# A change to a kernel

A Trainium2 kernel in Tile. Each change is traced through the code before it is run; then its result is given, and at the end why.

## The inputs

From the reference program:

~~~python
D_MODEL = 1024
BATCH = 1
SEQ = 1024
DEPTH = 1
N_META = 16
SSD_HEAD_DIM = 64
SSD_INNER = D_MODEL
SSD_HEADS = SSD_INNER // SSD_HEAD_DIM
SSD_GROUPS = 2
SSD_STATE = 128
SSD_CONV = 4
CHUNK = 128
SB_HEAD_DIM = 64
SB_WIDTH = D_MODEL
SB_HEADS = SB_WIDTH // SB_HEAD_DIM
Q_BLOCK = 128
MIX_WIDTH = SSD_INNER + SB_WIDTH
D_FF = 256 * ((8 * D_MODEL // 3 + 255) // 256)
FFN_CONV = 3
EPS = 1e-6
XBC_WIDTH = SSD_INNER + 2 * SSD_GROUPS * SSD_STATE
OFF_Z = 0
OFF_XBC = OFF_Z + SSD_INNER
OFF_DT = OFF_XBC + XBC_WIDTH
OFF_Q = OFF_DT + SSD_HEADS
OFF_K = OFF_Q + SB_WIDTH
OFF_V = OFF_K + SB_WIDTH
IN_COLS = OFF_V + SB_WIDTH
kernel_name = "hymba_ssd_stickbreaking_convffn_layer"
_drawn_inputs = setup_inputs
def setup_inputs(seed: int = 0) -> dict:
    key = jax.random.key(seed)
    ks = jax.random.split(key, 20)
    f32 = jnp.float32
    def gain(k, n):
        return 1.0 + 0.05 * jax.random.normal(k, (DEPTH, n), f32)
    dt0 = jnp.exp(jax.random.uniform(ks[5], (DEPTH, SSD_HEADS), f32,
                                     math.log(1e-3), math.log(1e-1)))
    dt_bias = dt0 + jnp.log(-jnp.expm1(-dt0))
    return {
        "x": jax.random.normal(ks[0], (BATCH, SEQ, D_MODEL), f32),
        "meta_tokens": jax.random.normal(ks[1], (N_META, D_MODEL), f32),
        "mix_pre_g": gain(ks[2], D_MODEL),
        "w_in": jax.random.normal(ks[3], (DEPTH, D_MODEL, IN_COLS), f32) * D_MODEL ** -0.5,
        "ssd_conv_w": jax.random.normal(ks[4], (DEPTH, SSD_CONV, XBC_WIDTH), f32) * SSD_CONV ** -0.5,
        "ssd_conv_b": 0.01 * jax.random.normal(ks[6], (DEPTH, XBC_WIDTH), f32),
        "ssd_dt_bias": dt_bias,
        "ssd_a_log": jnp.log(jax.random.uniform(ks[7], (DEPTH, SSD_HEADS), f32, 1.0, 16.0)),
        "ssd_d": 1.0 + 0.1 * jax.random.normal(ks[8], (DEPTH, SSD_HEADS), f32),
        "ssd_norm_g": gain(ks[9], SSD_INNER),
        "sb_norm_g": gain(ks[10], SB_WIDTH),
        "w_out": jax.random.normal(ks[11], (DEPTH, MIX_WIDTH, D_MODEL), f32) * MIX_WIDTH ** -0.5,
        "mix_post_g": gain(ks[12], D_MODEL),
        "ffn_pre_g": gain(ks[13], D_MODEL),
        "w_up": jax.random.normal(ks[14], (DEPTH, D_MODEL, 2 * D_FF), f32) * D_MODEL ** -0.5,
        "ffn_conv_w": jax.random.normal(ks[15], (DEPTH, FFN_CONV, D_FF), f32) * FFN_CONV ** -0.5,
        "ffn_conv_b": 0.01 * jax.random.normal(ks[16], (DEPTH, D_FF), f32),
        "w_down": jax.random.normal(ks[17], (DEPTH, D_FF, D_MODEL), f32) * D_FF ** -0.5,
        "ffn_post_g": gain(ks[18], D_MODEL),
    }
def setup_inputs(seed=0):
    import zlib
    import numpy as np
    out = dict(_drawn_inputs(seed))
    spreads = {}
    factors = {'ssd_conv_b': 6.711, 'ffn_conv_b': 8.0}
    for name, (base, spread) in spreads.items():
        noise = np.random.default_rng([zlib.crc32(name.encode()), seed]).standard_normal(out[name].shape)
        drawn = base * np.exp(spread * noise) if base else spread * noise
        out[name] = __import__('jax').numpy.asarray(drawn.astype(out[name].dtype))
    for name, factor in factors.items():
        out[name] = (out[name] * factor).astype(out[name].dtype)
    return out
~~~

## The kernel

This version passes the check below. Parts that the changes do not touch are left out, as marked.

~~~python
import itertools
from contextlib import ExitStack
import concourse.bass as bass
import concourse.tile as tile
from concourse import mybir
from concourse.masks import make_identity
from concourse._compat import with_exitstack
F32 = mybir.dt.float32
F32R = mybir.dt.float32r
BF16 = mybir.dt.bfloat16
AF = mybir.ActivationFunctionType
ALU = mybir.AluOpType
PSUM = bass.MemoryType.PSUM
DRAM = bass.MemoryType.DRAM
P = 128
D = 1024
KB = D // P
T = 1024
NM = 16
L = NM + T
# ... lines 21 to 24 left out
NT = T // P
XB = 12
EPS = 1e-6
NEG = -1.0e30
QSCALE = 0.125
TH = L // 2
CQ = TH // 2
QC = [(h, c) for h in range(2) for c in (0, CQ)]
QH = [QC[0], QC[2], QC[3], QC[1]]
NA = (NT + 1) * 16
# ... lines 35 to 41 stand in the diff
OFF22 = 34
FOFF = {"b21": 8, "b22": 40, "t4": 24, "t1": 48, "t2": 40, "t3": 40}
ORDERED = {mybir.EngineType.PE, mybir.EngineType.DVE, mybir.EngineType.Activation, mybir.EngineType.Pool}
SPEC = {1: ("a11", "b11", "A", True), 6: ("s2", "t2", "X", True), 5: ("s1", "t1", "Y", True),
        7: ("s3", "t3", "X", False), 2: ("a12", "b21", "A", False), 3: ("s4", "b22", "Y", False),
        4: ("a22", "t4", "X", False)}
DOWN = [(1, "a11", "b11"), (2, "a12", "b21"), (6, "s2", "t2"), (5, "s1", "b11"), (3, "s4", "b22"), (7, "s3", "b12"),
# ... lines 49 to 58 left out
def tile_layer(ctx: ExitStack, tc: tile.TileContext, x, meta, rows, parts,
               w_z, w_xbc, w_dt, w_q, w_k, w_v, w_out, w_up, w_down, out):
    nc = tc.nc
    mm = nc.tensor.matmul
    cp = ctx.enter_context(tc.tile_pool(name="const", bufs=1, side="left"))
    wp = ctx.enter_context(tc.tile_pool(name="weights", bufs=2, side="left"))
    dr = ctx.enter_context(tc.tile_pool(name="dram", bufs=1, space=DRAM))
# ... lines 66 to 68 left out
    def psum_stage(nm):
        if stage[0] is not None:
            stage[0][0].close()
        st = ExitStack()
        stage[0] = (st, st.enter_context(tc.tile_pool(name=nm, bufs=1, space=PSUM)))
    def psum_mm(name):
        return ps[0].tile([P, 512], F32, tag="mm", name=name, bufs=ps[1])
# ... lines 76 to 121 left out
    sq = const([P, L], F32, "sq")
# ... lines 123 to 127 left out
    xdd = [dr.tile([4, P, L], F32, name=f"xdd{g}", tag=f"xdd{g}") for g in range(2)]
    mixd = [dr.tile([P, D], F32, name=f"mixd{t}", tag=f"mixd{t}") for t in range(NT)]
    halod = [dr.tile([2, D], F32, name=f"halod{n}", tag=f"halod{n}") for n in range(3)]
    zd = [dr.tile([4, P, L], F32, name=f"zd{g}", tag=f"zd{g}") for g in range(2)]
# ... lines 132 to 137 left out
    def run(steps, n=None):
        for _ in steps if n is None else zip(range(n), steps):
            pass
# ... lines 141 to 150 left out
    def split_w(raw, nm, hl=None):
        h, l = hl or pair_w(nm)
        nc.scalar.activation(h, raw, AF.Copy)
        nc.gpsimd.tensor_tensor(l, raw, h.bitcast(F32), op=ALU.subtract)
        return [(h[:, s], l[:, s]) for s in (slice(0, 4), slice(4, 8))]
    LO4, HI4 = slice(0, 4), slice(4, 8)
    def load_w(src, name):
        raw = wp.tile([P, KB, P], F32, tag="wraw", name=f"wr_{name}")
        hi = wp.tile([P, KB, P], F32R, tag="whi", name=f"wh_{name}", bufs=WB)
# ... lines 160 to 162 left out
        nc.gpsimd.tensor_tensor(lo, raw, hi.bitcast(F32), op=ALU.subtract)
# ... lines 164 to 167 left out
    xp = xpool.enter_context(tc.tile_pool(name="xn", bufs=1, side="left"))
    tq = tpool.enter_context(tc.tile_pool(name="xt", bufs=1, side="left"))
# ... lines 170 to 174 left out
    def plain_steps(w, evac, name, halves_=False, skip=0, qs=None):
        hi, lo = w
        for half, c in qs or QH:
            s = skip if half == 0 and c == 0 else 0
            acc = psum_mm(f"pj_{name}_{half}_{c}")
            for k in range(KB):
                if halves_ and k and k % halves_ == 0:
                    yield 0
                xh, xl = xo[f"b{1 + k // 4}{1 + half}"]
                for j, (a, b) in enumerate(((hi, xh), (hi, xl), (lo, xh))):
                    mm(acc[:, :CQ - s], a[:, k, :], b[:, k % 4, c + s:c + CQ],
                       start=(k == 0 and j == 0), stop=(k == KB - 1 and j == 2))
            evac(acc, half * TH + c + s, CQ - s)
            yield 1
    sa_stack, head = ExitStack(), ExitStack()
    sr = sa_stack.enter_context(tc.tile_pool(name="craw", bufs=4, side="right"))
    def raw_tile(nm, zero=False):
        raw = sr.tile([P, L + 3], F32, tag="cr", name=f"craw_{nm}", bufs=4)
# ... lines 193 to 195 left out
    def conv_chain(nm, w, halves_=4):
        raw = raw_tile(nm, True)
        def ev(acc, c0, n):
            nc.scalar.activation(raw[:, 3 + c0:3 + c0 + n], acc[:, :n], AF.Copy)
        return raw, plain_steps(w, ev, nm, halves_)
    dtT = sq[:32]
    def dt_steps(hl):
        for half, c in QH:
            acc = psum_mm(f"pj_dt_{half}_{c}")
            for i in range(2 * KB):
                j, k = (i // KB, i % KB) if half == 0 and c == 0 else (i % 2, i // 2)
                mm(acc[:32, :CQ], hl[:, k, :], xo[f"b{1 + k // 4}{1 + half}"][j][:, k % 4, c:c + CQ],
                   start=i == 0, stop=i == 2 * KB - 1)
            nc.vector.tensor_copy(dtT[:, half * TH + c:half * TH + c + CQ], acc[:32, :CQ])
            yield
# ... lines 211 to 213 left out
        eng.tensor_tensor(l, raw, h.bitcast(F32), op=ALU.subtract)
        return hl
    class Duo:
        def __init__(self, i, nm, srcs, after, zero=False):
# ... lines 218 to 246 left out
        def view(self, jj, half):
            return self.raw[jj][:, 3 + half * TH:3 + (half + 1) * TH].rearrange("p (a n) -> p a n", n=CQ)
        def product(self, n):
# ... lines 250 to 254 left out
            for c in range(2):
                for k in range(4):
                    for j, (u, v) in enumerate(((hi, xh_), (hi, xl_), (lo, xh_))):
                        mm(acc[:, c, :CQ], u[:, k, :], v[:, k, c * CQ:(c + 1) * CQ],
# ... lines 259 to 263 left out
            src = acc[:, :, :CQ]
# ... lines 265 to 272 left out
    with tc.tile_pool(name="pre", bufs=3, side="right") as pre:
# ... lines 274 to 279 left out
            raw = wp.tile([P, KB, P], F32, tag="wraw", name=f"wr_{name}")
# ... lines 281 to 288 left out
        raw_dt = wp.tile([P, KB, 16], F32, tag="wraw", name="wr_dt")
# ... lines 290 to 313 left out
        def turn_x(i):
            t0, nr = spans[i]
            tps = []
            for hf in range(2):
                tp = (psum_tp, psum_z, psum_sd)[(2 * i + hf) % 3](f"xtp{i}_{hf}")
# ... lines 319 to 326 left out
            for a, e in cuts:
                half = a // TH
                c = (slice(None), slice(None), slice(a - half * TH, e - half * TH))
                p0, p1 = (tp[:, :, a - t0:e - t0] for tp in tps)
                pairs = [(p0, xo[f"b1{1 + half}"]), (p1, xo[f"b2{1 + half}"])]
                for src, (h, _) in pairs:
# ... lines 333 to 336 left out
                for r, o in ((TH - 8, 0), (L - 8, 8)):
# ... lines 338 to 350 left out
            hi = wp.tile([P, KB, P], F32R, tag="whi", name=f"wh_{name}", bufs=WB)
# ... lines 352 to 354 left out
        def split_lo(name, part):
            ks = slice(4 * part, 4 * part + 4)
# ... lines 357 to 404 left out
    s3 = t_stack.enter_context(tc.tile_pool(name="sx", bufs=1, side="left"))
    bcd = [[dr.tile([P, L], F32, name=f"bcd{g}{n}", tag=f"bcd{g}{n}") for n in range(2)] for g in range(2)]
    bnd = [dr.tile([P, NT + 1, P], F32, name=f"bnd{g}", tag=f"bnd{g}") for g in range(2)]
    qkd = [[dr.tile([P, 2, L], F32, name=f"qkd{p}{n}", tag=f"qkd{p}{n}") for n in range(2)] for p in range(8)]
    def to_tokens(src, dst, nm, part):
        tp = psum_mm(f"tt_{nm}_{part}").rearrange("p (a b) -> p a b", b=P)
# ... lines 411 to 418 left out
    def conv_acts(b, raw, nm, turned, store):
        box = {}
        def tap(j):
            if j == 0:
                box["d"] = sa.tile([P, L], F32, tag="cd", name=f"cd{nm}", bufs=2)
                nc.vector.tensor_scalar(box["d"], raw[:, 0:L], conv_w[:, b, 0:1], conv_b[:, b:b + 1],
                                        op0=ALU.mult, op1=ALU.add)
            else:
                nc.vector.scalar_tensor_tensor(box["d"], raw[:, j:j + L], conv_w[:, b, j:j + 1], box["d"],
# ... lines 428 to 432 left out
        def skip():
            xd = raw[:, 0:L]
            nc.scalar.activation(xd, box["d"], AF.Copy, scale=ssd_d[:, b:b + 1])
            nc.sync.dma_start(out=xdd[b // 4][b % 4], in_=xd)
        def turn_(part):
# ... lines 438 to 440 left out
            if part == 2:
                turned(box["t"])
        taps_ = [lambda j=j: tap(j) for j in range(4)] + [silu] + [skip] * (b < 8)
        return taps_, [lambda k=k: turn_(k) for k in range(3)] if turned else []
# ... lines 445 to 447 left out
    def done_x(g, b):
        def turned(i):
            def store(xt):
                cs = slice((b + i) * P, (b + i + 1) * P)
# ... lines 452 to 454 left out
        return lambda duo: done_conv(duo, [(4 * g + b + i, duo.raw[i], f"X{g}{b + i}", turned(i), None)
# ... lines 456 to 464 left out
    def done_z(g, b):
        def acts_(duo):
            def one(i):
                zt = duo.raw[i][:, 3 + M0:3 + L]
# ... lines 469 to 472 left out
    def done_qk(p):
        def acts_(duo):
            def one(i):
                s = M0 if i == 0 else 0
                raw = duo.raw[i][:, 3 + s:3 + L]
                h = sa.tile([P, L], F32R, tag="cd", name=f"qk{p}{i}", bufs=2)[:, s:]
                nc.scalar.activation(h, raw, AF.Copy)
                nc.vector.tensor_tensor(raw.bitcast(F32R), raw, h.bitcast(F32), op=ALU.subtract)
                for j, t in enumerate((h.bitcast(F32), raw)):
                    nc.sync.dma_start(out=qkd[p][i][:, j, s:], in_=t)
# ... lines 483 to 527 left out
    def dt_acts():
# ... lines 529 to 538 left out
        def turn_dt():
            tpd, dtb = psum_mm("tpd"), box["dtb"]
            for i in range(NT + 1):
                nr = NM if i == 0 else P
                c0 = 0 if i == 0 else NM + (i - 1) * P
                mm(tpd[:nr, i * 16:(i + 1) * 16], dtT[:, c0:c0 + nr], box["fold"], start=True, stop=True)
# ... lines 545 to 596 left out
        tiles = []
        for s in range(2):
            if pool is None:
                tiles.append(wp.tile([P, 2, 512], F32, tag="wraw", name=f"v{name}{kh}{fh}{s}"))
# ... lines 601 to 609 left out
    VSPEC = {1: ("a11", "b11", "A"), 2: ("a12", "b21", "A"), 6: ("s2", "t2", "B"), 7: ("s3", "t3", "B"),
# ... lines 611 to 614 left out
        raw = vq[VRAW[VSPEC[n][0]]][s]
        h, l = (wp.tile([P, 2, 512], F32R, tag=f"w{e}", name=f"vw{e}{n}{s}", bufs=WB) for e in ("hi", "lo"))
        nc.scalar.activation(h, raw, AF.Copy)
        nc.vector.tensor_tensor(l, raw, h.bitcast(F32), op=ALU.subtract)
# ... lines 619 to 621 left out
    c0_taps, _ = conv_acts(10, chains[1][0], "C0", None, bcd[0][1])
    dts = dt_acts()
    slots = [b0_taps[:2] + dts[0], b0_taps[2:], c0_taps[:2], c0_taps[2:] + b0_turns[:1], b0_turns[1:2], b0_turns[2:],
             dts[1]]
    for i, q in enumerate(duos):
# ... lines 627 to 629 left out
        for j, m in enumerate((1, 5, 2, 6, 7, 3, 4) if i == 0 else (1, 6, 5, 7, 2, 3, 4)):
            q.product(m)
            if i == 0:
                if m == 1:
                    d0.split_4()
                elif m == 6:
                    split_t(t4l.bitcast(F32), xo["t4"], nc.vector)
            if n is not None:
                if m == 1:
                    n.split_22()
                elif m == 6:
                    n.sums()
                elif m == 7:
                    n.split_3()
                elif m == 2:
                    n.split_1()
                elif m == 3:
                    n.split_4()
            elif m in (7, 2):
# ... lines 649 to 652 left out
        slots = q.done(q)
# ... lines 654 to 657 left out
        if i + 1 == n_early:
            t_stack.close()
            vl = v_stack.enter_context(tc.tile_pool(name="vl", bufs=1, side="left"))
# ... lines 661 to 667 left out
    vdz = dr.tile([(NT + 1) * P + 1, D], F32, name="vd", tag="vd")
    vd, vdp = vdz[1:], vdz[:(NT + 1) * P]
    vcd = [dr.tile([P, D], F32, name=f"vcd{n}", tag=f"vcd{n}") for n in range(2)]
# ... lines 671 to 683 left out
    def v_out(t, half, fh, src):
        r0 = half * TH + t * P
        nc.sync.dma_start(out=vd[r0:r0 + P, 512 * fh:512 * fh + 512], in_=src)
    def v_product(n, t, s):
        _, xn, bk = VSPEC[n]
# ... lines 689 to 691 left out
        acc = vbank[bk, t]
# ... lines 693 to 703 left out
        elif n == 2:
# ... lines 705 to 707 left out
        elif n in (6, 7):
            add(v_tile((n - 5, t)), acc, vacc[0, t], op=ALU.add)
        elif n == 5:
            add(vacc[2, t], acc, vacc[2, t], op=ALU.add)
            v_out(t, 1, 1, vacc[2, t])
        elif n == 4:
# ... lines 714 to 718 left out
    def v_tail():
        acc = stage[0][1].tile([P, 512], F32, tag="vB0", name="vtail")
# ... lines 721 to 727 left out
        for c in range(4):
            rows_ = slice(32 * c, 32 * c + 16)
            nc.scalar.activation(vt_[rows_], acc[rows_, 0:256], AF.Copy)
            for o, r0 in ((0, TH - 8), (8, L - 8)):
                nc.sync.dma_start(out=vd[r0:r0 + 8, 256 * c:256 * c + 256], in_=vt_[32 * c + o:32 * c + o + 8])
# ... lines 733 to 748 left out
    for d, u in zip(vcd, (vd, vdp)):
# ... lines 750 to 759 left out
    st_pool = stp_.enter_context(tc.tile_pool(name="stage", bufs=2, side="right"))
    qkp = stp_.enter_context(tc.tile_pool(name="qkp", bufs=2, side="right"))
    halves = (slice(0, 64), slice(64, 128))
    heads = {}
    qk_blocks = [(w, p) for p in range(NQA, 8) for w in range(2)]
    ready = {}
    def block_w(n):
        if n < len(qk_blocks) and n not in ready:
# ... lines 768 to 781 stand in the diff
            for i, end in enumerate(chain(n, QC)):
                if i == 1:
                    block_w(n + 1)
                yield end
        for half in range(2):
            for n in (len(qk_blocks) - 2, len(qk_blocks) - 1):
                for i, end in enumerate(chain(n, QC[2 * half:2 * half + 2])):
                    if i == 1:
                        block_w(n + 1)
                    if i == 7 and n == len(qk_blocks) - 1:
                        left[0] += 1
                    yield end
    def load_k(p):
        if p < 8:
            k = qkp.tile([P, 2, L], F32R, tag="k", name=f"k{p}")
            nc.sync.dma_start(out=k.bitcast(F32), in_=qkd[p][1])
            qm = qkp.tile([P, 2, 2], F32, tag="qm", name=f"qm{p}")
            nc.sync.dma_start(out=qm, in_=qkd[p][0][:, :, M0:NM])
# ... lines 800 to 808 stand in the diff
            if t == 5:
                yield
            a, nr = (M0, 2) if t == 0 else (NM + (t - 1) * P, P)
            mm(pt[:nr, t:t + 1], sq[:, a:a + nr], ones[:, 0:1], start=True, stop=True)
        ms = pool.tile([P, NT + 1], F32, tag="tms", name=f"tms{nm}")
        nc.vector.memset(ms[:, 0:1], 1.0)
# ... lines 815 to 819 left out
    with tc.tile_pool(name="ssd", bufs=1, side="right") as sp:
# ... lines 821 to 824 left out
        for g in range(2):
            bt = sp.tile([P, L], F32, tag=f"bt{g}", name=f"bt{g}")
            ct = sp.tile([P, L], F32, tag=f"ct{g}", name=f"ct{g}")
            bn = sp.tile([P, NT + 1, P], F32, tag=f"bn{g}", name=f"bn{g}")
            nc.sync.dma_start(out=bt, in_=bcd[g][0])
# ... lines 830 to 832 left out
            state[g] = bt, bn, ct
        bcs = {}
        def load_bc(g, c):
            nr = NM if c == 0 else P
            bc = bcs[g, c] = sp.tile([P, 8, P], F32, tag="bc", name=f"bc{g}_{c}", bufs=2)
            nc.sync.dma_start(out=bc[:nr, :, :nr], in_=acsd[16 * c + 8 * g:16 * c + 8 * g + 8, :nr].unsqueeze(0)
                              .to_broadcast([nr, 8, nr]))
        def chunk_weights(g, c):
            bt, bn, ct = state[g]
            nr = NM if c == 0 else P
            c0 = 0 if c == 0 else NM + (c - 1) * P
            hs = slice(8 * g, 8 * g + 8)
            nm = f"{g}_{c}"
# ... lines 846 to 848 left out
            em, bc = sp.tile([P, 8, P], F32, tag="em", name=f"em{nm}", bufs=2), bcs.pop((g, c))
# ... lines 850 to 853 left out
            cb = psum_tp(f"cb{nm}")[:, 0, :]
            mm(cb[:nr, :nr], bt[:, c0:c0 + nr], ct[:, c0:c0 + nr], start=True, stop=True)
            cbm = sp.tile([P, P], F32, tag="cbm", name=f"cbm{nm}")
            nc.vector.tensor_tensor(cbm[:nr, :nr], cb[:nr, :nr], tri[:nr, :nr], op=ALU.mult)
# ... lines 858 to 864 left out
        def chunk_outputs(g, c, em, xdt, prev):
            bt, bn, ct = state[g]
            nr = NM if c == 0 else P
            c0 = 0 if c == 0 else NM + (c - 1) * P
            hs = slice(8 * g, 8 * g + 8)
            nm = f"{g}_{c}"
            y0 = M0 if c == 0 else 0
            zk = sp.tile([P, 4, P], F32, tag="zk", name=f"zk{nm}", bufs=2)
            nc.sync.dma_start(out=zk[:, :, y0:nr], in_=zd[g][:, :, c0 + y0:c0 + nr].rearrange("b p t -> p b t"))
            xd = sp.tile([P, 4, P], F32, tag="xd", name=f"xd{nm}", bufs=2)
            nc.sync.dma_start(out=xd[:, :, y0:nr], in_=xdd[g][:, :, c0 + y0:c0 + nr].rearrange("b p t -> p b t"))
            yt = None
            if c > 0:
                yf = psum_sd(f"yf{nm}")
                mm(yf[:nr], ct[:, c0:c0 + nr], prev, start=True, stop=True)
# ... lines 880 to 883 left out
            if c < NT:
# ... lines 885 to 887 left out
                st = psum_sd(f"st{nm}")
                mm(st, bn[:nr, c, :], xw[:nr].rearrange("p h d -> p (h d)"), start=True, stop=True)
                nprev = sp.tile([P, 512], F32, tag=f"prev{g}", name=f"pv{nm}", bufs=2)
                if c == 0:
                    nc.vector.tensor_copy(nprev, st)
                else:
# ... lines 894 to 896 left out
                    nc.vector.tensor_tensor(nprev, st, nprev, op=ALU.add)
            return yt, zk, xd, nprev
        def chunk_store(g, c, em, xdt, yt, zk, xd):
            nr = NM if c == 0 else P
            c0 = 0 if c == 0 else NM + (c - 1) * P
            nm = f"{g}_{c}"
# ... lines 903 to 911 left out
            ts = slice(y0, nr)
# ... lines 913 to 918 left out
            if g == 1:
                nc.vector.tensor_reduce(out=sq[:, c0 + y0:c0 + nr],
                                        in_=squares.pop(c)[:, :, ts].rearrange("p b t -> p t b"),
# ... lines 922 to 944 left out
        load_k(0)
        load_q(0)
        load_q(1)
    roll = ExitStack()
    rp = roll.enter_context(tc.tile_pool(name="roll", bufs=2, side="right"))
    meta_q = rp.tile([P, 8, 32], F32, tag="mtq", name="meta_q", bufs=1)
# ... lines 951 to 976 stand in the diff
    psum_stage("psB")
    ps[:] = stage[0][1], 1
    apool = ExitStack()
    ap = apool.enter_context(tc.tile_pool(name="attn", bufs=1, side="right"))
    cmask = ap.tile([P, NT, 32], BF16, name="cmask", tag="cmask")
    nc.gpsimd.memset(cmask, 1.0)
    for op_, base, mul, col in ((ALU.is_ge, 0, 1, 0), (ALU.is_ge, NM - 1, -1, 0), (ALU.is_gt, -NM, -1, 1)):
        nc.gpsimd.affine_select(out=cmask, in_=cmask, compare_op=op_, fill=0.0, base=base,
                                pattern=[[-NM * mul, NT], [col, 32]], channel_multiplier=mul)
    edges, ys_of = {}, {}
# ... lines 987 to 999 stand in the diff
            if ci == 2:
                yield
            z = psum_zz(f"z{nm}_{ci}")
            for s_, (u, r) in enumerate(((qh, kh), (ql, kh), (qh, kl))):
                for h, j in zip(halves, range(2)):
                    mm(z[:, j, :w], u[h, :], r[h, a:a + w], start=s_ == 0, stop=s_ == 2)
            nc.scalar.activation(bt[:, :, a:a + w], z[:, :, :w], AF.Sigmoid, scale=QSCALE)
            if ci == 0:
                nc.gpsimd.tensor_tensor(bt[:, :, n - P:n], bt[:, :, n - P:n],
                                        low.unsqueeze(1).to_broadcast([P, 2, P]), op=ALU.mult)
            nc.scalar.activation(kp[:, :, a:a + w], z[:, :, :w], AF.Sigmoid, scale=-QSCALE)
        for j in range(2):
            nc.vector.tensor_tensor_scan(kp[:, j][:, ::-1], kp[:, j][:, ::-1], bt[:, j][:, ::-1], 0.0,
                                         op0=ALU.mult, op1=ALU.add)
        nc.gpsimd.tensor_copy(edges[p][:, :, i, :], kp[:, :, m:n])
        turn.append((p, i, kp))
    def block_turn(p, i, bt, ths):
        nm = f"{p}_{i}"
        for u in range(i // 4 + 1):
            nb = min(4, i + 1 - 4 * u)
            tw = psum_zz(f"tw{nm}_{u}").rearrange("p h (b c) -> p h b c", c=P)
            for j in range(2):
# ... lines 1022 to 1029 stand in the diff
    def block_mix(p, i, ths):
        v = heads[p][2]
        nm = f"{p}_{i}"
        av = psum_av(f"av{nm}")
        for u, (nb, th) in enumerate(ths):
            for b in range(nb):
# ... lines 1036 to 1042 stand in the diff
        cb = edges.pop(p)
# ... lines 1044 to 1050 stand in the diff
        return th
    def edge_mix(p, th):
        vc = heads.pop(p)[2][:, NT]
        av = psum_zz(f"avc{p}")[:, 0, :256]
        for j in range(2):
            mm(av[halves[j], :], vc[:, halves[j]], th[:, j, :256], start=True, stop=True)
        ysc = ys_of.pop(p)
        tail = ysc[:, :, 96:P]
        nc.vector.tensor_tensor(tail, av.rearrange("p (t c) -> p t c", c=32), tail, op=ALU.add)
        nc.sync.dma_start(out=yd1[:, :, p, :].rearrange("t d c -> d t c"), in_=ysc)
        flat = ysc.rearrange("p t c -> p (t c)")
# ... lines 1062 to 1068 stand in the diff
        mv = rp.tile([P, NT, P], F32, tag="rv", name="meta_v")[:NM]
        nc.sync.dma_start(out=mv, in_=vd[0:NM, :].rearrange("t (p c) -> t p c", c=P))
        z = psum_zz("zm")
        for p in range(8):
            mm(z[:32, 0, :NM], meta_q[:, p, :], meta_k[:, p, :], start=p == 0, stop=False)
        pick = ap.tile([NM, 16, 2], BF16, tag="pick", name="pick")
        nc.vector.tensor_copy(pick, identb[:NM, M0:NM].unsqueeze(1).to_broadcast([NM, 16, 2]))
        mm(z[:32, 0, :NM], pick.rearrange("p a b -> p (a b)"), maskb[:NM, :NM], start=False, stop=True)
        kpt = ap.tile([32, NM + 1], F32, tag="kpm", name="kpm")
        btt = ap.tile([32, 1, NM], F32, tag="btm", name="btm")
        nc.gpsimd.memset(kpt[:, NM:], 1.0)
        nc.scalar.activation(kpt[:, :NM], z[:32, 0, :NM], AF.Sigmoid, scale=-QSCALE)
        nc.scalar.activation(btt[:, 0], z[:32, 0, :NM], AF.Sigmoid, scale=QSCALE)
        nc.vector.tensor_tensor_scan(kpt[:, 0:NM][:, ::-1], kpt[:, 0:NM][:, ::-1],
                                     ones[:32, 0:1].to_broadcast([32, NM]), 1.0, op0=ALU.mult, op1=ALU.mult)
        nc.gpsimd.tensor_tensor(btt[:, 0], btt[:, 0], kpt[:, 1:NM + 1], op=ALU.mult)
        yield
        tw = psum_zz("twm")
        nc.tensor.transpose(tw[:NM, 0, :32], btt[:, 0, :], ident[:32, :32])
        wc = ap.tile([NM, 32], F32, tag="wcm", name="wcm")
        nc.vector.tensor_copy(wc, tw[:NM, 0, :32])
        yield
# ... lines 1091 to 1104 left out
        wr = tile_ if tile_ is not None else wp.tile([P, D], F32, tag="wraw", name=f"wor{half}{k}")
# ... lines 1106 to 1110 left out
    def wout_steps(slots, half, gain, res, raws_):
        nm = "ab"[half]
        for k in range(8):
            wr = raws_.pop(0) if raws_ else raw_w(half, k, None)
# ... lines 1115 to 1119 left out
            yield
    def own_slots(pool):
        return lambda k, nm: [pool.tile([P, D], F32R, tag=f"wo{c}{k}", name=f"wo{c}{nm}{k}", bufs=1) for c in "hl"]
    def quarter_slots():
        tags, free = ["b11h", "b11l", "b21h", "b21l", "b22h", "b22l", "bxh", "bxl"], []
        def slots(k, nm):
            if not free:
                tag = tags.pop(0)
                flat = x_tile(xp, tag, f"wo{nm}{tag}").rearrange("p a b -> p (a b)")
                free.extend(flat[:, o * D:(o + 1) * D] for o in range(2))
            return free.pop(0), free.pop(0)
# ... lines 1131 to 1138 left out
        nc.sync.dma_start(out=y0, in_=yh1 if half else yd[0])
        return y0
    def halo_rows(pool, half, y0, w, acc):
        for k in range(8):
            yield 0
            for c in range(4):
                mm(acc[32 * c:32 * c + 2, :], y0[:, k, :], w[k][c // 2][:, 512 * (c % 2):512 * (c % 2) + 512].bitcast(F32),
                   start=k == 0, stop=k == 7)
        for a in (0, 256):
            mh = pool.tile([P, 256], F32, tag="cb" if a == 0 else "ma", name=f"mh{half}_{a}", bufs=2 if a == 0 else 1)
            for c in range(4):
                b = 512 * (c % 2) + a
                rows_ = slice(32 * c, 32 * c + 2)
                nc.scalar.activation(mh[rows_], acc[rows_, a:a + 256], AF.Copy)
                nc.sync.dma_start(out=halod[2 * half + c // 2][:, b:b + 256], in_=mh[rows_])
    yraw = [lambda name: wp.tile([P, 8, P], F32, tag="wraw", name=name)]
    def load_y(half, t, yk):
        nc.sync.dma_start(out=yk, in_=yd1[t - 1] if half else yd[t])
        return yk
    def split_y(pool, half, t, tags, yk=None, eng=nc.gpsimd):
        nm = f"{half}_{t}"
# ... lines 1160 to 1167 left out
    def out_steps(half, t, w, y, evac):
        yh, yl = y
        for hf in range(2):
            acc = psum_mm(f"mo{half}_{t}_{hf}")
            cs = slice(512 * hf, 512 * hf + 512)
            for k, (wh, wl) in enumerate(w):
                if k and k % 2 == 0:
                    yield 0
# ... lines 1176 to 1178 left out
            yield 1
    stage_tile = [lambda name: st_pool.tile([P, 2, CQ], F32R, tag="st", name=name).bitcast(F32)
                  .rearrange("p a b -> p (a b)")[:, :512]]
    def ssd_half(w, ys):
        for t in range(1, NT + 1):
            y = ys.pop(0)
            def ev(acc, cs, t=t):
                ma = stage_tile[0](f"ma{t}_{cs.start}")
                nc.scalar.activation(ma, acc, AF.Copy, scale=r_ssd[:, t:t + 1])
                nc.sync.dma_start(out=mixd[t - 1][:, cs], in_=ma)
            for i, end in enumerate(out_steps(0, t, w, y, ev)):
                if i == 3 and t < NT - 1:
                    ys.append(split_y(wp, 0, t + 2, ("whi", "wlo", WB)))
                yield end
    wo1 = ExitStack()
    turn, mix = [], []
    taken = [0]
    def begin_turn():
        tp_, ti, bt = turn.pop(0)
        ths = []
        mix.append((tp_, ti, ths))
        steps = block_turn(tp_, ti, bt, ths)
        next(steps, None)
        return steps
    meta_steps = attend_meta()
    ys1, wres = [], []
    copied = [None]
    wsteps = wout_steps(quarter_slots(), 0, ssd_g, wres, [])
    y0a = halo_y(ap, 0)
    def fill_steps():
        yield from fill
        yield from halo_rows(ap, 0, y0a, wres, psum_mm("halo0"))
        yield 1
        yield from first
    first = ssd_half(wres, ys1)
    work = fill_steps()
    halo_k, closed = [0], [1]
    def do(n):
        for _ in range(n):
            if left[0] == 2 and halo_k[0] < 9:
                if halo_k[0] > len(wres):
# ... lines 1220 to 1226 stand in the diff
    pe_order = ExitStack()
    pe_order.enter_context(tc.manual_schedule(engines={mybir.EngineType.PE}))
# ... lines 1229 to 1280 stand in the diff
    run(meta_steps)
    while not closed[0]:
        do(1)
    pe_order.close()
    apool.close()
    roll.close()
# ... lines 1287 to 1294 left out
    ctx.enter_context(tc.tile_pool(name="edge", bufs=1, side="right")).tile([P, 16], F32, name="edge", tag="edge")
    opool = ExitStack()
    op = opool.enter_context(tc.tile_pool(name="outp", bufs=2, side="right"))
    est = wo1.enter_context(tc.tile_pool(name="est", bufs=2, side="left"))
# ... lines 1299 to 1303 left out
    ahead = [raw_w(1, k, None if k % 6 < 2 else est.tile([P, D], F32, tag="wr", name=f"worb{k}", bufs=4)) for k in range(8)]
    worb = list(ahead)
    second = wout_steps(own_slots(op), 1, sb_g, wres2, ahead)
# ... lines 1307 to 1311 left out
    acc = small[:, 0, 0:256]
# ... lines 1313 to 1319 left out
    for n, i in enumerate(work):
# ... lines 1321 to 1325 left out
        with tc.issue_after(recent[0].ins):
# ... lines 1327 to 1339 left out
    mh = est.tile([P, 256], F32, tag="ma", name="mh1", bufs=1)
    for c in range(4):
        rows_ = slice(32 * c, 32 * c + 2)
        nc.scalar.activation(mh[rows_], acc[rows_, :], AF.Copy)
        nc.sync.dma_start(out=halod[2][:, 256 * c:256 * c + 256], in_=mh[rows_])
# ... lines 1345 to 1347 left out
    bp = bpool.enter_context(tc.tile_pool(name="xb", bufs=1, side="left"))
    f1 = fpool.enter_context(tc.tile_pool(name="ff1", bufs=1, side="left"))
    qp = qpool.enter_context(tc.tile_pool(name="xq", bufs=1, side="left"))
# ... lines 1351 to 1371 left out
    def after(t, mt, nr, xt, xn, junk):
# ... lines 1373 to 1375 left out
        yield
# ... lines 1377 to 1380 left out
        yield
        ss2 = f1.tile([P, 1], F32, tag="oss", name=f"oss2{t}", bufs=2)
        nc.scalar.activation(junk, mt, AF.Square, scale=D ** -0.5, accum_out=ss2[:nr])
        yield
        r2 = rstd_of(f1, ss2[:nr], 1, nr, f"ff{t}")
        yield
        nc.vector.scalar_tensor_tensor(xn or last_norm[0], mt, r2[:nr], gffn[:nr], op0=ALU.mult, op1=ALU.mult)
    def turn_x2(t, nr, xn, tps):
# ... lines 1389 to 1393 left out
        if t < 5:
            a = 0 if t == 0 else 2 + (t - 1) * P
            s = (slice(None), slice(None), slice(a, a + nr))
# ... lines 1397 to 1402 left out
        s = (slice(None), slice(None), slice(a, a + P))
# ... lines 1404 to 1410 left out
        yield
# ... lines 1412 to 1414 left out
        yield
# ... lines 1416 to 1419 left out
    def edge_x2():
        e0 = (slice(None), slice(None), slice(0, 2))
        e1 = (slice(None), slice(None), slice(HW - 2, HW))
# ... lines 1423 to 1427 left out
    def split_x(name, a, b, eng):
        s = (slice(None), slice(None), slice(a, b))
        h, l = rt[name]
        raw = {"t1": xa, "t3": xb, "t4": xc, "t2": xd}[name]
        nc.scalar.activation(h[s], raw[s], AF.Copy)
        eng.tensor_tensor(l[s], raw[s], h[s].bitcast(F32), op=ALU.subtract)
    def split_b22(eng):
        h, l = rt["b22"]
        for s, raw in ((slice(2, 2 + 2 * P), b22s[0]), (slice(0, 2), b22e)):
# ... lines 1437 to 1459 left out
    class Problem:
# ... lines 1461 to 1485 left out
        def out(self, a, cs):
            c = self.cols[cs[0]][1]
            return self.acc[a][:, cs[0] if len(cs) == 1 else slice(cs[0], cs[-1] + 1), :c]
        def product(self, n, cs=None, post=True):
# ... lines 1490 to 1493 left out
            for c in cs:
                c0, nn = self.cols[c]
                for k in range(4):
                    for j, (u, v) in enumerate(((hi, xh_), (hi, xl_), (lo, xh_))):
                        mm(acc[:, c, :nn], u[:, k, :], v[:, k, c0:c0 + nn],
# ... lines 1499 to 1504 left out
        def plain(self, wn, xn, acc, first):
            (hi, lo), (xh_, xl_) = self.w[wn], rt[xn]
            for c, (c0, nn) in enumerate(self.cols):
                for k in range(4):
                    for j, (u, v) in enumerate(((hi, xh_), (hi, xl_), (lo, xh_))):
                        mm(acc[:, c, :nn], u[:, k, :], v[:, k, c0:c0 + nn],
                           start=first and k == 0 and j == 0, stop=k == 3 and j == 2,
                           skip_group_check=not first)
        def first_half(self, ws, acc, dst, part):
            self.plain(ws[0], "b11", acc, True)
            nc.scalar.activation(dst[1], part(acc), AF.Copy)
            yield
# ... lines 1517 to 1522 left out
        def post(self, n, cs=(0,)):
            (self.after_u if self.gu else self.after_g)(n, cs)
        def gr(self, jj, half, cs):
            a = 2 * half + cs[0]
            return self.g[jj][:, a if len(cs) == 1 else slice(a, a + len(cs)), :]
        def after_g(self, n, cs):
            if n == 1 and cs[0] == 0:
                self.g = [f1.tile([P, 4, 258], F32, tag="gr", name=f"gr{self.p}_{jj}", bufs=2) for jj in (1, 0)][::-1]
# ... lines 1531 to 1534 left out
            elif n == 2:
                nc.scalar.activation(c11, self.out("A", cs), AF.Copy)
            elif n == 6:
                add(c12, self.out("X", cs), c21, op=ALU.add)
            elif n == 5 and self.p == 1:
                add(c22, self.out("Y", cs), c21, op=ALU.add)
            elif n == 7 and self.p == 1:
                add(c22, self.out("X", cs), c22, op=ALU.add)
            elif n == 7:
                add(c22, self.out("X", cs), c21, op=ALU.add)
                add(c22, self.out("Y", cs), c22, op=ALU.add)
            elif n == 3:
                add(c12, self.out("Y", cs), c12, op=ALU.add)
            elif n == 4:
                add(c21, self.out("X", cs), c21, op=ALU.add)
        def scale(self, jj):
            j = 2 * self.p + jj
            ga = f2.tile([P, T], F32, tag=f"ga{jj}", name=f"ga{j}", bufs=2)
# ... lines 1553 to 1565 left out
        def after_u(self, n, cs):
# ... lines 1567 to 1579 left out
            elif n == 6:
                add(u2, X, p1, op=ALU.add)
            elif n == 7:
# ... lines 1583 to 1586 left out
            elif n == 2:
                times(j1, 0, A)
                self.store("a11", acts[j1][:, :512])
            elif n == 3:
                add(u2, Y, u2, op=ALU.add)
                times(j1, 1, u2)
            elif n == 4:
# ... lines 1594 to 1596 left out
                self.f = acts.pop(j1), acts.pop(j2)
# ... lines 1598 to 1614 left out
        nc.gpsimd.tensor_tensor(l, raw, h.bitcast(F32), op=ALU.subtract)
# ... lines 1616 to 1621 left out
    norm = iter(())
    for t in range(1, NT + 1):
# ... lines 1624 to 1627 left out
        if mts:
            mt = mts.pop(0)
# ... lines 1630 to 1632 left out
        def ev2(acc, cs, mt=mt, t=t):
# ... lines 1634 to 1639 left out
        if t == 7:
            xt8 = qp.tile([P, D], F32, name="xr8", tag="xr8")
            nc.sync.dma_start(out=xt8, in_=x[T - P:, :])
            for jj in range(2):
                load_raw(jj, 0, wp, "wraw", 2)
        steps = out_steps(1, t, wres2, ys.pop(0), ev2)
        run(steps, 2)
        run(norm, 1)
        if len(pend) > 1:
            turn = pend.pop(0)()
            run(turn, 2)
# ... lines 1651 to 1653 left out
            run(turn)
# ... lines 1655 to 1657 left out
        elif t == 3:
            halo_norm = after(0, halo_mt, 2, halo_xt, halo_mo, halo_mo)
            run(halo_norm, 1)
        elif t == 4:
# ... lines 1662 to 1665 left out
        elif t == NT:
# ... lines 1667 to 1691 left out
        elif t == 5:
# ... lines 1693 to 1754 left out
    f2 = fpool.enter_context(tc.tile_pool(name="ff2", bufs=1, side="left"))
# ... lines 1756 to 1772 left out
    u0.f = acts.pop(0), acts.pop(1)
    for name, (jj, half) in (("a11", (0, 0)), ("a22", (1, 1)), ("a12", (1, 0))):
# ... lines 1775 to 1779 left out
    def fetch_w(pool, names, p):
        for nm in names:
            jj, hf = int(nm[1]) - 1, int(nm[2]) - 1
            wd[nm, p] = pool.tile([P, 512], F32, tag=f"{nm}{p}", name=f"{nm}_{p}")
# ... lines 1784 to 1790 left out
    def split_step(s):
# ... lines 1792 to 1799 left out
        for k, raw in enumerate((araw.pop(s), wd[b, p])):
# ... lines 1801 to 1807 left out
        for at, args in ((18 + k, ("b11", "b12", "b11", ALU.subtract)), (16 + 2 * k if k < 2 else 32 + k, ("b21", "b21", "b22", ALU.subtract)),
                         (37 + k, ("b12", "b22", "b12", ALU.subtract)), (44 + k, ("b21", "b21", "b11", ALU.add))):
            W_SUMS.setdefault(at, []).append((k, *args))
    for i in range(2, NFF):
# ... lines 1812 to 1815 left out
        for m in (1, 5, 6, 2, 7, 3, 4) if i == 2 else (1, 6, 5, 7, 2, 3, 4):
# ... lines 1817 to 1822 left out
            elif i == 3 and m == 6:
                probs[2].scale(1)
                probs[2].taps(1)
            elif i == 3 and m == 5:
                probs[2].gelu(1)
            if n is None:
# ... lines 1829 to 1836 left out
                elif m in (2, 3):
# ... lines 1838 to 1844 left out
            elif m == (2 if i == 2 else 7):
                n.split_3()
            elif m == (7 if i == 2 else 2):
                n.split_1()
            elif m == 3:
# ... lines 1850 to 1853 left out
            elif q.gu == 0 and m == 4:
# ... lines 1855 to 1862 left out
    def down_mm(s, tbs):
        n, a, b, p = steps2[s]
        hi, lo = dops[s]
        for t in tbs:
# ... lines 1867 to 1869 left out
            c = slice(t * P, (t + 1) * P)
# ... lines 1871 to 1880 left out
    slots = [ta.tile([P, 4 * HW], F32, tag=f"{n}{e}", name=f"slot{n}{e}") for n in ("b22", "t4") for e in "hl"]
# ... lines 1882 to 1889 left out
    def half_tail(h, t, hf):
        fg, ht, ms = tails[h, t]
        f = banks["A", t] if (h, hf) == (1, 0) else facc[h, hf, t]
        c = slice(512 * hf, 512 * hf + 512)
# ... lines 1894 to 1904 left out
    def end_tail(h, t):
        fg, ht, ms = tails.pop((h, t))
        r0 = (4 * h + t) * P
        w = 512 if (h, t) == (1, 3) else D
        for c in range(0, D, w):
            cs = slice(c, c + w)
# ... lines 1911 to 1923 left out
    for s in range(n2):
# ... lines 1925 to 1932 left out
        elif s == n2 - 3:
# ... lines 1934 to 1946 left out
        elif s == 5:
# ... lines 1948 to 1950 left out
            db = down.enter_context(tc.tile_pool(name="db", bufs=1, side="left"))
# ... lines 1952 to 1956 left out
        for _ in range(2 if s > 5 and s % 2 else 1):
            if wload and (wload[0][0] is not None or s > 5):
                pool, nm, k = wload.pop(0)
# ... lines 1960 to 1966 left out
        if todo and not (n == 7 and p > NPR - 3):
            todo.pop(0)()
        if p == NPR - 1:
# ... lines 1970 to 1981 left out
            elif n == 7:
# ... lines 1983 to 2020 left out
def kernel(**inputs):
# ... lines 2022 to 2030 left out
    args.append(nc.dram_tensor("out_0", (T, D), F32, kind="ExternalOutput").ap())
# ... lines 2032 to 2034 left out
    return r.results[0]["out_0"].reshape(1, T, D)
~~~

## The check

Each version is built for the chip and then run in the instruction-level simulator with its race detector on. The run must end, and the outputs must be finite and agree with the reference within bounds. A version can fail by a data race, a semaphore race, a deadlock, NaN or inf, wrong values, a read of memory that it has not written, or a refusal by the build. The simulator fills memory that was never written with NaN and refuses most reads of bytes that still belong to an earlier tile. Tile gives a tile its slot at its first write; tiles of one tag take their slots in the order in which the code first writes them, while other ready work may be reordered; a deadlock over slots is found when the kernel is built.

## Change 1, to the kernel above

~~~diff
--- before.py
+++ after.py
@@ -35,7 +35,9 @@
 NQA = 4
 SCAN_FILL = 36
 OUT_FILL = 14
-FILL_AT = (1, 1, 1, 4, 5, 6, 6, 6)
+FILL_AT = (2, 1)
+BLOCKS = (7, 0, 6, 1, 5, 2, 4, 3)
+TURN_LAG = 3
 HW = 514
 HF = 2176
 WR = 130
@@ -768,14 +770,19 @@
             w, p = qk_blocks[n]
             ready[n] = load_w((w_q, w_k)[w][p], f"{'qk'[w]}{p}")
         return ready.get(n)
-    left = [0]
+    left, via_sbuf = [0], [0]
     def qk_fill():
         def chain(n, qs):
             which, p = qk_blocks[n]
             def ev(acc, c0, m):
                 st = st_pool.tile([P, 2, CQ], F32R, tag="st", name=f"st{which}{p}{c0}")
                 nc.scalar.activation(st[:, 0, :m], acc[:, :m], AF.Copy)
-                nc.vector.tensor_tensor(st[:, 1, :m], acc[:, :m], st[:, 0, :m].bitcast(F32), op=ALU.subtract)
+                if via_sbuf[0]:
+                    raw = st_pool.tile([P, CQ], F32, tag="sw", name=f"sw{which}{p}{c0}", bufs=1)
+                    nc.scalar.activation(raw[:, :m], acc[:, :m], AF.Copy)
+                    nc.gpsimd.tensor_tensor(st[:, 1, :m], raw[:, :m], st[:, 0, :m].bitcast(F32), op=ALU.subtract)
+                else:
+                    nc.vector.tensor_tensor(st[:, 1, :m], acc[:, :m], st[:, 0, :m].bitcast(F32), op=ALU.subtract)
                 nc.sync.dma_start(out=qkd[p][which][:, :, c0:c0 + m], in_=st[:, :, :m].bitcast(F32))
             return plain_steps(block_w(n), ev, f"{'qk'[which]}{p}", 2, M0 * (which == 0), qs)
         for n in range(len(qk_blocks) - 2):
@@ -800,9 +807,9 @@
             heads[p] = [qm, k, None, None]
     def load_q(n):
         if n < 8 * NT:
-            p, i = n // NT, n % NT
-            qs[n] = qkp.tile([P, 2, P], F32R, tag="q", name=f"q{p}_{i}", bufs=4)
-            nc.sync.dma_start(out=qs[n].bitcast(F32), in_=qkd[p][0][:, :, NM + i * P:NM + (i + 1) * P])
+            p, i = n // NT, BLOCKS[n % NT]
+            qs[p, i] = qkp.tile([P, 2, P], F32R, tag="q", name=f"q{p}_{i}", bufs=4)
+            nc.sync.dma_start(out=qs[p, i].bitcast(F32), in_=qkd[p][0][:, :, NM + i * P:NM + (i + 1) * P])
     qs = {}
     def token_rstd(r, pool, nm, pt):
         for t in range(NT + 1):
@@ -951,26 +958,27 @@
     meta_k = rp.tile([P, 8, NM], F32, tag="mtk", name="meta_k", bufs=1)
     nc.gpsimd.memset(meta_q, 0.0)
     def load_v(p):
-        if p < 8:
-            cs = slice(p * P, (p + 1) * P)
-            v = rp.tile([P, NT + 1, P], F32, tag="rv", name=f"v{p}")
-            nc.sync.dma_start(out=v[:, :NT], in_=vd[0:T, cs].rearrange("(t r) c -> r t c", r=P))
-            nc.sync.dma_start(out=v[:, NT], in_=vcd[0][:, cs])
-            for a, b in ((0, 5), (5, NT + 1)):
-                w = rp.tile([P, 5, P], F32, tag="rw", name=f"w{p}_{a}", bufs=1)
-                e = min(b, NT)
-                nc.sync.dma_start(out=w[:, :e - a], in_=vdp[a * P:e * P, cs].rearrange("(t r) c -> r t c", r=P))
-                if b > NT:
-                    nc.sync.dma_start(out=w[:, NT - a], in_=vcd[1][:, cs])
-                nc.gpsimd.tensor_tensor(v[:, a:b], v[:, a:b], w[:, :b - a], op=ALU.subtract)
-            heads[p][2] = v
+        cs = slice(p * P, (p + 1) * P)
+        v = rp.tile([P, NT + 1, P], F32, tag="rv", name=f"v{p}")
+        nc.sync.dma_start(out=v[:, :NT], in_=vd[0:T, cs].rearrange("(t r) c -> r t c", r=P))
+        nc.sync.dma_start(out=v[:, NT], in_=vcd[0][:, cs])
+        heads[p][2] = v
+        for a, b in ((0, 5), (5, NT + 1)):
+            w = rp.tile([P, 5, P], F32, tag="rw", name=f"w{p}_{a}", bufs=1)
+            e = min(b, NT)
+            nc.sync.dma_start(out=w[:, :e - a], in_=vdp[a * P:e * P, cs].rearrange("(t r) c -> r t c", r=P))
+            if b > NT:
+                nc.sync.dma_start(out=w[:, NT - a], in_=vcd[1][:, cs])
+            yield
+            nc.gpsimd.tensor_tensor(v[:, a:b], v[:, a:b], w[:, :b - a], op=ALU.subtract)
     def meta_of(p):
         qm, k = heads[p][:2]
         for j in range(2):
             nc.vector.tensor_tensor(meta_q[halves[j], p, 4 * p + 2 * j:4 * p + 2 * j + 2],
                                     qm[halves[j], 0], qm[halves[j], 1], op=ALU.add)
         nc.vector.tensor_tensor(meta_k[:, p, :], k[:, 0, 0:NM].bitcast(F32), k[:, 1, 0:NM].bitcast(F32), op=ALU.add)
-    load_v(0)
+    run(load_v(0))
+    via_sbuf[0] = 1
     stage[0][0].close()
     stage[0] = None
     ps_stack.close()
@@ -987,13 +995,15 @@
     def block_weights(p, i):
         kh, kl = (heads[p][1][:, j] for j in range(2))
         nm = f"{p}_{i}"
-        q = qs.pop(8 * p + i)
+        q = qs.pop((p, i))
         qh, ql = q[:, 0], q[:, 1]
-        if i == 0:
+        if p not in edges:
             edges[p] = ap.tile([P, 2, NT, NM], F32, tag="cb", name=f"cb{p}", bufs=2)
         n = NM + (i + 1) * P
-        kpt = ap.tile([P, 2, L], F32, tag="kp", name=f"kp{nm}", bufs=4)
-        btt = ap.tile([P, 2, L], F32, tag="bt", name=f"bt{nm}", bufs=3)
+        big = i > 3
+        size, tag = (L, "b") if big else (NM + NT * P // 2, "s")
+        kpt = ap.tile([P, 2, size], F32, tag="kp" + tag, name=f"kp{nm}", bufs=2)
+        btt = ap.tile([P, 2, size], F32, tag="bt" + tag, name=f"bt{nm}", bufs=1 + big)
         kp, bt = kpt[:, :, 0:n], btt[:, :, 0:n]
         m = n - NM
         for ci, (a, w) in enumerate(key_chunks(n)[::-1]):
@@ -1022,8 +1032,11 @@
                 for b in range(nb):
                     c0 = (4 * u + b) * P
                     nc.tensor.transpose(tw[:, j, b, :], bt[:, j, c0:c0 + P], ident)
-            th = ap.tile([P, 2, 4, P], F32, tag="th", name=f"th{nm}_{u}", bufs=2)
-            copied[0] = nc.scalar.activation(th[:, :, :nb, :], tw[:, :, :nb, :], AF.Copy).ins
+            th = ap.tile([P, 2, 4, P], F32, tag="th", name=f"th{nm}_{u}", bufs=4)
+            if u:
+                nc.vector.tensor_copy(th[:, :, :nb, :], tw[:, :, :nb, :])
+            else:
+                copied[0] = nc.scalar.activation(th[:, :, :nb, :], tw[:, :, :nb, :], AF.Copy).ins
             ths.append((nb, th))
             if u == 0:
                 yield
@@ -1036,7 +1049,7 @@
                 kb = 4 * u + b
                 for j in range(2):
                     mm(av[halves[j], :], v[:, kb, halves[j]], th[:, j, b, :], start=kb == 0, stop=kb == i)
-        if i == 0:
+        if p not in ys_of:
             ys_of[p] = ap.tile([P, NT, P], F32, tag="ysc", name=f"ysc{p}", bufs=2)
         nc.scalar.activation(ys_of[p][:, i, :], av, AF.Copy)
     def edge_turn(p):
@@ -1044,7 +1057,7 @@
         tw = psum_zz(f"twc{p}").rearrange("p h (b c) -> p (h b) c", c=P)
         for j in range(2):
             nc.tensor.transpose(tw[:, j, :], cb[:, j].rearrange("p t c -> p (t c)"), ident)
-        th = ap.tile([P, 2, 4, P], F32, tag="th", name=f"thc{p}", bufs=2).rearrange("p h b c -> p h (b c)")
+        th = ap.tile([P, 2, 4, P], F32, tag="th", name=f"thc{p}", bufs=4).rearrange("p h b c -> p h (b c)")
         for j in range(2):
             nc.vector.tensor_tensor(th[:, j, :256].rearrange("p (t c) -> p t c", c=32),
                                     tw[:, j, 96:P].unsqueeze(1).to_broadcast([P, NT, 32]), cmask, op=ALU.mult)
@@ -1062,7 +1075,7 @@
         if p == 0:
             nc.scalar.activation(sq[:, NM:L], flat, AF.Square)
         else:
-            sqt = ap.tile([P, 2, 4, P], F32, tag="th", name=f"sqb{p}", bufs=2).rearrange("p h b c -> p (h b c)")
+            sqt = ap.tile([P, 2, 4, P], F32, tag="th", name=f"sqb{p}", bufs=4).rearrange("p h b c -> p (h b c)")
             nc.scalar.activation(sqt, flat, AF.Square)
             nc.gpsimd.tensor_tensor(sq[:, NM:L], sq[:, NM:L], sqt, op=ALU.add)
     def attend_meta():
@@ -1220,7 +1233,7 @@
                     return
                 halo_k[0] += 1
             closed[0] = next(work, 1)
-    shares = [FILL_AT[i] for _ in range(8) for i in range(NT)]
+    shares = [FILL_AT[i % 2] for i in range(8 * NT)]
     total = 2 * (64 - 4 - SCAN_FILL) + 9 + 2 * OUT_FILL
     def share(n):
         return round(total * sum(shares[:n]) / sum(shares))
@@ -1229,52 +1242,57 @@
     edge = None
     meta_of(0)
     load_q(2)
+    vsteps = iter(())
     for step in range(8 * NT):
-        p, i = step // NT, step % NT
+        p, n = step // NT, step % NT
+        i = BLOCKS[n]
         budget = [share(step + 1) - share(step)]
         def some(n):
             n = min(n, budget[0])
             budget[0] -= n
             do(n)
         load_q(step + 3)
+        due = mix[:1]
+        turned = begin_turn() if len(turn) >= TURN_LAG else iter(())
         block = block_weights(p, i)
         next(block, None)
-        if mix:
-            block_mix(*mix.pop(0))
-        if p > 0 and i == 3:
+        if p > 0 and n == 4:
             edge_mix(p - 1, edge)
         some(2)
         run(block)
         some(1)
-        ahead = iter(())
-        if len(turn) > 3:
-            ahead = begin_turn()
-            some(1)
-        run(ahead)
+        run(turned)
         some(9)
-        if i == 1:
+        for d in due:
+            mix.remove(d)
+            block_mix(*d)
+        if n == 1:
             load_k(p + 1)
-        elif i == 4:
-            load_v(p + 1)
-        elif i == 6 and p < 7:
+        elif n == 4 and p < 7:
+            vsteps = load_v(p + 1)
+        elif n == 6 and p < 7:
             meta_of(p + 1)
-        if p > 0 and i == 2:
+        if n > 3:
+            next(vsteps, None)
+        if p > 0 and n == 3:
             edge = edge_turn(p - 1)
         if len(wres) < min(8, 4 * left[0]):
             run(wsteps, 1)
         if left[0] == 2 and len(wres) >= 6 and taken[0] < 2:
             taken[0] += 1
             ys1.append(split_y(wp, 0, taken[0], ("whi", "wlo", WB), None, nc.vector))
-        if p == 7 and 2 < i < 6:
+        if p == 7 and 2 < n < 6:
             run(meta_steps, 1)
-        if p == 0 and i == 3:
+        if p == 0 and n == 3:
             run(token_rstd(r_ssd, ap, "a", psum_zz("pta")[:, 0, :]))
     while turn or mix:
-        if mix:
-            block_mix(*mix.pop(0))
+        due = mix[:1]
         if turn:
             run(begin_turn())
         do(4)
+        for d in due:
+            mix.remove(d)
+            block_mix(*d)
     edge = edge_turn(7)
     do(4)
     edge_mix(7, edge)
~~~

### Trace

**1. Hunks.**
- Constants: `FILL_AT = (2, 1)`, `BLOCKS`, `TURN_LAG = 3`.
- `ev`: under `via_sbuf`, new tag "sw" (bufs=1), a second ScalarE copy of `acc`, subtract on GpSimd.
- `load_q`: key `(p, BLOCKS[n % NT])`, tag "q".
- `load_v`: now a generator with the `p < 8` guard removed; tags "rv", "rw".
- `block_weights`: "cb" made at the first visit; tags kpb/kps (bufs=2), btb (2), bts (1).
- `block_turn`: "th" bufs=4; the copy for u>0 moves to VectorE.
- `block_mix`: "ysc" made at the first visit.
- `edge_turn`, `edge_mix`: "th" bufs=4.
- `shares`: alternates 2, 1.
- Main loop: turn begun before the block, mix moved to the end of the step, edge steps at n=3 and n=4, V loaded in steps.
- Tail loop: mix after the turn.

**2. Operands in `ev`.** GpSimd reads `raw` and `st[:, 0]`, both in SBUF; `acc` in PSUM is read only by ScalarE. The Trainium skill, "PSUM — Partial Sum Buffer", forbids GpSimd any PSUM operand, and none occurs. `raw[:, :m]` is written on the line before its read. The next "sw" write waits for a GpSimd subtract that needs only two earlier ScalarE copies. A GpSimd write to an F32R tile already stands in `split_w` (`l`) and has the same operand form.

**3. Query keys.** `load_q(0)`, `(1)`, `(2)` give (0,7), (0,0), (0,6); step s loads s+3 and pops `(p, BLOCKS[n])`. Loader and reader use the same map, and four tiles are live for bufs=4. At step 61, n=64 is stopped by `n < 8 * NT`.

**4. Shapes.** The small size is 16 + 1024//2 = 528; the largest small block, i=3, has n = 16 + 512 = 528 and fits exactly. `BLOCKS` puts big blocks (7,6,5,4) on even steps and small ones (0,1,2,3) on odd steps.

**5. Pipeline by hand.**
- Steps 0–2: `turn` has length 0, 1, 2 at the start; no turn begins.
- Step 3: length 3, so block B0 is turned; `due` was taken before and is empty.
- Step 4: `due = [B0]`, B1 turned, B0 mixed at the end.
- In general B(s−3) is turned in step s and B(s−4) is mixed at its end.
- After step 63: turn = [B61, B62, B63], mix = [B60]. The tail mixes 60, 61, 62, 63 in four trips and stops.

`mix.remove(d)` meets `d` itself at index 0, so no tile comparison takes place.

**6. kp slots.** Can kp(s) wait on a later PE instruction? It takes the slot of kp(s−4), same parity, bufs=2. The readers of that tile after its scans are the transposes of the turn begun at step s−1 and completed by `run(turned)` in that step, plus the `edges` copy. The transposes precede the z matmuls of step s in PE order; the `edges` copy, on GpSimd, is traced before them. The u=1 transposes of B(s−3) follow `run(block)` for B(s), but they read the other tag. No cycle forms.

**7. bt slots.** bts has one slot: bt(s) waits for the scans of block s−2 on VectorE, which need only z, the sigmoids and the GpSimd multiply by `low` of step s−2. The slot frees in time.

**8. th slots, bufs=4.** An odd step turns a big block (u=0 and u=1, two tiles); an even step turns a small block (one tile). For p ≥ 1:

| step n | written | freed |
|---|---|---|
| 1 | a, b (block p−1, i=4) | the small tile of n=0, at the end |
| 2 | c (p−1, i=3) | a, b at the end |
| 3 | d, e (p, i=7), then thc | c at the end, before `edge_turn` |
| 4 | f (p, i=0), then sqb | thc in `edge_mix`; d, e only at the end |

At n=4, `begin_turn` writes f: d, e, thc and f fill four slots. `edge_mix` then writes sqb, a fifth tile.

**9. Does sqb deadlock?** If slots were a strict ring, sqb would need d's slot. d is released by `block_mix` at the end of step 4. The PE stream before that mix includes the fill work. Whether this depends on ScalarE instructions queued behind the Square decides the matter.

Slots come from a free pool at the first write. thc's readers are the two `mm(av[halves[j], :], vc..., th[:, j, :256])` in `edge_mix`, issued before the Square. The Square reads `flat`, which needs that matmul through `tensor_tensor(tail, av..., tail)`. thc is therefore released before sqb could be written in any case, and sqb takes its slot. Only PE is under `manual_schedule`, so ScalarE may also run other ready work first. The peak is four. For p=1, `edge_mix(0)` writes `sq` and makes no sqb.

**10. Edge timing.** Are all eight `ys_of[p-1][:, i, :]` written before `edge_mix` at n=4? The last block of p−1 is B(8p−1), mixed at the end of step 8p+3, before `heads.pop(p-1)` at step 8p+4. `edges[p-1]` is complete at step 8p−1 and popped at n=3. `edges[p]` is never recreated after its pop, since all blocks of p precede it. ysc(p) is first made at the end of step 8p+4, after `ys_of.pop(p-1)`; at most two tiles are live. After the tail, `edge_turn(7)` and `edge_mix(7)` see everything.

**11. V steps.**
- n=4: loads v and w(0), yields.
- n=5: subtract 0:5, loads w(5), yields.
- n=6: subtract 5:9 against `w[:, :4]`; columns 0–2 come from `vdp`, column 3 from `vcd[1]`.
- n=7: exhausted.

`heads[p+1]` exists from `load_k` at n=1. The first read of v(p+1) is at step 8(p+1)+4, after both subtracts. v(p+1) needs the "rv" slot of v(p−1), released by `edge_mix(p-1)` earlier in the same step 4. `p < 7` replaces the removed guard.

**12. meta_v.** At p=7, n=3, `mv` takes "rv" while v6 and v7 are live. Its DMA waits for v6, freed by `edge_mix(6)` at n=4. The first segment's PE work (`zm`) reads only meta_q, meta_k, pick and maskb. The code that reads `mv` is left out; it lies after the second yield, at n=5. `load_q` DMAs traced after it on the sync queue are needed only three steps later. No cycle shows.

**13. PSUM.** The `psum_zz` buffer count is left out. At `next(block)` the live tiles are tw(u=0), whose copy is already traced, and z for ci=0,1, each with its sigmoids traced before the yield. Each release depends on earlier work only. The VectorE copy of `tw` is fp32 from PSUM to SBUF, one PSUM input, which is legal. `copied[0]` still gets every u=0 copy.

**14. Space, bytes per partition.**
- kp before: 4×8320 = 33280; after: 2×8320 + 2×4224 = 25088.
- bt before: 24960; after: 16640 + 4224 = 20864.
- th before: 8192; after: 16384.

The attention pool falls by 4096. "sw" adds 260×4 = 1040 bytes, padded to 1056, to `st_pool`, which opens before the SSD pool. The total for that phase cannot be formed from the printed lines.

**15. Fill budget.** `share` still sums to `total`; `halo_rows` and `first` are gated by `left[0]`, `halo_k` and `wres` in partly omitted lines. The weights 2,1 bring the K/Q fill earlier than 1,1,1,4… did within each head. With 96 weight units and total = 2×24+9+28 = 85, each head gets about 10.6 steps, the same per-head sum as before. At `load_k(p+1)`, n=1, the share is 3/12 of the head before against 2/30, so stores come no later at that point. At step 5, `load_q` of the next head sees about 8/12 to 9/12 done, against 12/30 to 18/30 before.

**16. Forecast.** No certain fault appears. The riskiest new access is the fifth "th" tile, sqb, at n=4; it is closed by `tensor_tensor(tail, av..., tail)`, which places thc's last read before the Square. The risks left are the extra 1056 bytes in the SSD phase and the omitted PSUM counts. A pass is expected.

Verdict before the run: it passes the check (chance of passing: 70 in 100).

### Result

The version deadlocked.

~~~text
DeadlockException: Deadlock detected!
Tile v6_8863 (needed by I-8864, InstDMACopy from kernel.py::963) is waiting for a slot of tag 'rv' of pool 'roll' (bufs=2); all of that tag's slots are held by v4_7849, v5_8352.
Tile w6_5_8925 (needed by I-8926, InstDMACopy from kernel.py::969) is waiting for a slot of tag 'rw' of pool 'roll' (bufs=1); all of that tag's slots are held by w6_0_8866.
Tile k7_9166 (needed by I-9167, InstDMACopy from kernel.py::804) is waiting for a slot of tag 'k' of pool 'qkp' (bufs=2); all of that tag's slots are held by k5_8152, k6_8656.
Tile yh0_4_9270 (needed by I-9272, InstActivation from kernel.py::1177) is waiting for a slot of tag 'whi' of pool 'weights' (bufs=3); all of that tag's slots are held by yh0_1_8364, yh0_2_8420, yh0_3_8907.
Tile yk0_6_10057 (needed by I-10058, InstDMACopy from kernel.py::1169) is waiting for a slot of tag 'wraw' of pool 'weights' (bufs=2); all of that tag's slots are held by yk0_4_9268, yk0_5_9655.
Tile q5_3_8793 (needed by I-8794, InstDMACopy from kernel.py::812) is waiting for a slot of tag 'q' of pool 'qkp' (bufs=4); all of that tag's slots are held by q5_1_8544, q5_2_8660, q5_4_8738, q5_5_8611.
Tile mo0_1_0_8719 (needed by I-8720, InstMatmult from kernel.py::1190) is waiting for a slot of tag 'mm' of pool 'psB' (bufs=1); all of that tag's slots are held by halo0_8328.
Tile mh0_0_8701 (needed by I-8702, InstActivation from kernel.py::1165) is waiting for a slot of tag 'cb' of pool 'attn' (bufs=2); all of that tag's slots are held by cb4_8038, cb5_8555.
If the tiles on a line above must be live at the same time, raise bufs= for their tag or give some of them another tag.
  line 2050, in kernel: with tile.TileContext(nc) as tc:
~~~

## Trying a fix

The message has `mo0_1_0` waiting for the one "mm" slot, held by `halo0`, and `mh0_0` waiting for "cb", held by `cb4` and `cb5`. `halo_rows` must copy `halo0` into `mh0_0`. `cb4` is freed only by the transposes of `edge_turn(4)`, at n=3 of head 5. `FILL_AT = (2, 1)` allots round(85*63/96) = 56 units before n=2 and 58 after it. With 48 units of fill and 9 of halo, unit 57 evacuates `halo0` and unit 58 begins `mo0_1_0`, before those transposes in the fixed PE order: a cycle. The old weights gave 57 after i=4, past `edge_turn` at i=2. The other waits likely follow from the stopped PE. The halo copy needs a slot independent of the edge tiles; its own tag supplies it at any pace of the fill.

~~~diff
--- before.py
+++ after.py
@@ -1159,5 +1159,5 @@
                    start=k == 0, stop=k == 7)
         for a in (0, 256):
-            mh = pool.tile([P, 256], F32, tag="cb" if a == 0 else "ma", name=f"mh{half}_{a}", bufs=2 if a == 0 else 1)
+            mh = pool.tile([P, 256], F32, tag=f"mh{a}" if a == 0 else "ma", name=f"mh{half}_{a}", bufs=1)
             for c in range(4):
                 b = 512 * (c % 2) + a
~~~

`mh0_0` takes a fresh slot, so `halo0` is emptied without `edge_turn(4)` and `mo0_1_0` can start. The edge tiles keep two slots, enough for `cb4` and `cb5`, and `cb6` comes after `edge_turn(4)`. The new tag costs 256*4 = 1024 bytes per partition against the 4096 that the attention pool gave up. A second cycle hidden behind this one, over "whi", "rv" or a left-out PSUM count, is the remaining risk; none shows in the printed order. Chance of passing: 82 in 100.

The patched version passed the check.

The pass bears out that the build stopped because `mh0_0` waited, at this pace of the fill, for a slot held by the edge tiles. Giving it a tag of its own cures the fault for the check (the patched version was not run on a chip); no order is added and every part of the change stays. It gives up 1024 bytes per partition. The split into 48 units of fill assumes left-out use of `SCAN_FILL`, which the try stated flatly. No other printed user of "cb" needs mending.

## Why change 1 failed

The rule comes from the stated check: a tile waits at its first write for a slot of its tag, whoever holds it, and what frees that slot must not stand in the PE order behind work that needs the waiting tile. Before the change, share(43) = 54 and `edge_turn` ran at `i == 2`, so the slot was free before unit 57; only pacing protected the borrowed tag.

On a chip. The build stops while the instructions are being ordered, so no program exists and nothing reaches a chip.

The trace in hindsight. No step counted the slots of tag "cb". For the edge tiles, step 10 checked only the data: "`edges[p-1]` is complete at step 8p−1 and popped at n=3". The printed `halo_rows(ap, 0, ...)` call and its `tag="cb" if a == 0` show a user in the same pool besides the edge tiles, two of which are live from n=0 to n=3.

Step 15 had total = 85 and rightly found "the same per-head sum as before", but it tested only the K/Q stores, where the printed `share` could have placed the halo copy. `ps[:] = stage[0][1], 1` and the manual PE order were also printed; step 13 looked only at `psum_zz`.

The byte counts of step 14 and the fractions of step 15 recount correctly. Step 16's choice of sqb as the riskiest access was wrong, and the fault it missed lay in a function that the change did not touch. The patched version keeps "sw" and the PSUM counts that step 16 listed as risks, and passed.

To carry over. When a change shifts the pacing of interleaved filler work or delays a tile's last reader under a fixed PE order, list every user of each tag in the pool, unchanged functions included. Work out the step in which each borrowed-tag tile is first written, and check that the PE work needed to free its slot precedes, in PE order, every matmul that must wait for that tile.
